# A change to a kernel

A Trainium2 kernel in raw Bass. Each change is traced through the code before it is run; then its result is given, and at the end why.

## The inputs

From the reference program:

~~~python
D_MODEL = 1024
BATCH = 1
SEQ = 512
DEPTH = 1
EPS = 1e-6
CONV_CH = 512
CONV_K = 31
N_HEADS = 8
HEAD_DIM = 64
ATT_W = N_HEADS * HEAD_DIM
N_IDX_HEADS = 4
IDX_DIM = 64
TOPK_MAX = 256
Q_BLOCK = 128
NUM_BUCKETS = 32
MAX_DISTANCE = 128
SSM_HEADS = 8
SSM_HEAD_DIM = 64
SSM_INNER = SSM_HEADS * SSM_HEAD_DIM
SSM_GROUPS = 2
SSM_STATE = 128
SSM_CONV_K = 4
SSM_XBC = SSM_INNER + 2 * SSM_GROUPS * SSM_STATE
CHUNK = 128
D_MIX = CONV_CH + ATT_W + SSM_INNER
COL_SIZES = [CONV_CH, CONV_CH,
             ATT_W, ATT_W, ATT_W,
             N_IDX_HEADS * IDX_DIM, IDX_DIM, N_IDX_HEADS,
             SSM_INNER, SSM_XBC, SSM_HEADS]
SPLITS = [int(v) for v in np.cumsum(COL_SIZES)[:-1]]
D_IN = int(sum(COL_SIZES))
D_FF = 2816
FFN_CONV_K = 3
kernel_name = "hybrid_conv_dsa_ssd_block"
_drawn_inputs = setup_inputs
def setup_inputs(seed: int = 0) -> dict:
    key = jax.random.key(seed)
    ks = jax.random.split(key, 24)
    f32 = jnp.float32
    nrm = lambda k, shape, scale: jax.random.normal(k, shape, f32) * scale
    gain = lambda k, shape: 1.0 + 0.05 * jax.random.normal(k, shape, f32)
    dt0 = jnp.exp(jax.random.uniform(ks[14], (DEPTH, SSM_HEADS), f32, math.log(1e-3), math.log(1e-1)))
    return {
        "x": jax.random.normal(ks[0], (BATCH, SEQ, D_MODEL), f32),
        "rel_bias": nrm(ks[1], (NUM_BUCKETS, N_HEADS), 0.1),
        "norm_mix_g": gain(ks[2], (DEPTH, D_MODEL)),
        "w_in": nrm(ks[3], (DEPTH, D_MODEL, D_IN), D_MODEL ** -0.5),
        "conv_dw_w": nrm(ks[4], (DEPTH, CONV_K, CONV_CH), CONV_K ** -0.5),
        "conv_dw_b": nrm(ks[5], (DEPTH, CONV_CH), 0.02),
        "conv_ln_g": gain(ks[6], (DEPTH, CONV_CH)),
        "conv_ln_b": nrm(ks[7], (DEPTH, CONV_CH), 0.02),
        "q_norm_g": gain(ks[8], (DEPTH, HEAD_DIM)),
        "k_norm_g": gain(ks[9], (DEPTH, HEAD_DIM)),
        "ssm_conv_w": nrm(ks[10], (DEPTH, SSM_CONV_K, SSM_XBC), SSM_CONV_K ** -0.5),
        "ssm_conv_b": nrm(ks[11], (DEPTH, SSM_XBC), 0.02),
        "dt_bias": dt0 + jnp.log(-jnp.expm1(-dt0)),
        "a_log": jnp.log(jax.random.uniform(ks[12], (DEPTH, SSM_HEADS), f32, 1.0, 16.0)),
        "d_skip": gain(ks[13], (DEPTH, SSM_HEADS)),
        "ssm_norm_g": gain(ks[15], (DEPTH, SSM_INNER)),
        "w_out": nrm(ks[16], (DEPTH, D_MIX, D_MODEL), D_MIX ** -0.5),
        "norm_ffn_g": gain(ks[17], (DEPTH, D_MODEL)),
        "w_up": nrm(ks[18], (DEPTH, D_MODEL, 2 * D_FF), D_MODEL ** -0.5),
        "ffn_conv_w": nrm(ks[19], (DEPTH, FFN_CONV_K, 2 * D_FF), FFN_CONV_K ** -0.5),
        "ffn_conv_b": nrm(ks[20], (DEPTH, 2 * D_FF), 0.02),
        "w_down": nrm(ks[21], (DEPTH, D_FF, D_MODEL), D_FF ** -0.5),
    }
def setup_inputs(seed=0):
    import zlib
    import numpy as np
    out = dict(_drawn_inputs(seed))
    spreads = {}
    factors = {'rel_bias': 7.377,
     'conv_dw_b': 4.379,
     'conv_ln_g': 2.891,
     'conv_ln_b': 8.0,
     'q_norm_g': 8.0,
     'k_norm_g': 8.0,
     'ssm_conv_b': 3.871,
     'd_skip': 4.747,
     'ffn_conv_b': 4.471}
    for name, (base, spread) in spreads.items():
        noise = np.random.default_rng([zlib.crc32(name.encode()), seed]).standard_normal(out[name].shape)
        drawn = base * np.exp(spread * noise) if base else spread * noise
        out[name] = __import__('jax').numpy.asarray(drawn.astype(out[name].dtype))
    for name, factor in factors.items():
        out[name] = (out[name] * factor).astype(out[name].dtype)
    return out
~~~

## The kernel

This version passes the check below. Parts that the changes do not touch are left out, as marked.

~~~python
from contextlib import ExitStack
import numpy as np
import concourse.bass as bass
from concourse import mybir
ALU = mybir.AluOpType
ACT = mybir.ActivationFunctionType
AX_X = mybir.AxisListType.X
F32 = mybir.dt.float32
F32R = mybir.dt.float32r
BF16 = mybir.dt.bfloat16
P = 128
SEQ, DM = 512, 1024
NT = SEQ // P
KD = DM // P
EPS = 1e-6
CONV_CH, CONV_K = 512, 31
NH, HD = 8, 64
NPAIR = NH // 2
NIH, ID = 4, 64
TOPK = 128
NBUCKET, MAXDIST = 32, 128
SH, SP_, SG, SK = 8, 64, 2, 4
D_FF, FK = 2816, 3
NF = D_FF // P
COLS = np.cumsum([0, CONV_CH, CONV_CH, 512, 512, 512, NIH * ID, ID, NIH, 512, 1024, SH])
C_CA, C_CG, C_Q, C_K, C_V, C_IQ, C_IK, C_IW, C_Z, C_XBC, C_DT = [int(v) for v in COLS[:-1]]
MASKED = -3.0e38
TAKEN = -3.3e38
NG = 640
R_CB, R_LG, R_LB, R_SW, R_SB, R_FB = 0, 4, 8, 12, 44, 52
R_QG, R_KG = 96, 97
N_ROW0 = 98
R_CW = N_ROW0
R_FW = R_CW + CONV_K * 4
N_PRM = R_FW + FK * 2 * NF
MIX_TILE = {"att": 4, "conv": 0, "ssm": 8}
CHUNKS = [("iq", 0)]
for what in "qkv":
    CHUNKS += [(what, 0), (what, 1)]
CHUNKS += [("conv", j) for j in range(4)] + [("xbc", j) for j in range(4)] + [("z", 0), ("z", 1)]
CHUNKS += [("out", (g, half)) for g in MIX_TILE for half in range(2)]
UP0 = len(CHUNKS)
CHUNKS += [("up", j) for j in range(NF)]
DN0 = len(CHUNKS)
CHUNKS += [("down", j) for j in range(NF // 2)]
NSLOT = 2
UNIT_AT = [2 * u for u in range(16)]
BF_CONSTS = 3
def bucket_onehot():
    n = np.maximum(511 - np.arange(NG), 0)
    nf = np.maximum(n, 1).astype(np.float32)
    half = NBUCKET // 2
    large = half + (np.log(nf / np.float32(half)) / np.float32(np.log(MAXDIST / half))
                    * np.float32(NBUCKET - half)).astype(np.int32)
    b = np.where(n < half, n, np.minimum(large, NBUCKET - 1))
    return (np.arange(NBUCKET)[:, None] == b[None, :]).astype(np.float32)
TOP_SLOTS = (9, 34)
DW_SLOTS = (38, 49, 69)
SSD_SLOTS = (67, 71, 76, 80)
DW_POOL = 1
POOL_COLS = 640
POOL_LO = [c for c in range(UP0) if CHUNKS[c] not in (("k", 1), ("v", 1))]
def turn_banks(b):
    return 1 if 2 * P * (b + 1) <= 512 else 2
def make_plan():
    slots = [[("mg", n // 4, n % 4)] for n in range(4 * UP0)]
    front = [[] for _ in slots]
    def put(n, *steps):
        slots[n] += steps
    fill = [[] for _ in slots]
    for c in range(1, UP0 + 1):
        fill[4 * c - 4].append(("hi", c))
        fill[4 * c - 3].append(("lo", c))
    def spread(steps, a, b):
        for i, st_ in enumerate(steps):
            fill[a + i * (b - a + 1) // len(steps)].append(st_)
    at = {c: 4 * n for n, c in enumerate(CHUNKS[:UP0])}
    put(2, ("ev", "iq", 0))
    put(3, ("small",), ("ev", "ik", 0), ("ev", "iq", 1))
    put(4, ("iwT",), ("dt", 0))
    put(6, ("dt", 1))
    put(8, ("dt", 2))
    for n, b in ((5, 1), (6, 2), (8, 3)):
        put(n, *[("idx", b, h) for h in range(NIH)])
    rounds = [(k, b, r) for r in range(TOPK // 8) for k in ("topmax", "topmark") for b in (1, 2, 3)]
    spread(rounds, *TOP_SLOTS)
    put(TOP_SLOTS[1] + 1, *[("sel", b) for b in (1, 2, 3)])
    put(1, ("gtab",))
    for h in range(NH):
        put(11 + h, ("tbias", h))
    for w, what in enumerate("qk"):
        n = at[(what, 1)]
        for t in range(NT):
            put(n + 1 + t, ("qkev", what, t))
        fill[n + 4].append(("qkms", what))
        front[n + 7].append(("qkn", what))
        put(n + 8, ("qkT", what, 0), ("qkT", what, 1))
        put(n + 9, ("qkT", what, 2), ("qkT", what, 3))
    for t in range(NT):
        put(at[("v", 1)] + 1 + t, ("ev", "v", t))
    a0 = at[("v", 1)] + 4
    for u in range(NT * NPAIR):
        b, hp = divmod(u, NPAIR)
        n = a0 + UNIT_AT[u]
        put(n, ("score", u, b, hp))
        front[n + 1].append(("logit", u, b, hp))
        front[n + 2].append(("share", u))
        for e in range(turn_banks(b)):
            put(n + 2 + e, ("turn", u, b, hp, e))
            front[n + 3 + e].append(("evT", u, b, e))
        n += 2 + turn_banks(b)
        put(n, ("pv", u, b, hp))
        if hp == NPAIR - 1:
            front[n + 1].append(("attout", b))
    for j in range(4):
        n = at[("conv", j)]
        put(n + 2, ("ev", "cg", j))
        put(n + 4, ("ev", "ca", j))
    for n in (1, 3):
        fill[at[("conv", n)] + 5] += [("glu", n - 1), ("glu", n)]
    d0, d1, d2 = DW_SLOTS
    spread([("dw", 0, i) for i in range(CONV_K)], d0, d1)
    spread([("dwp", DW_POOL, i) for i in range(1, CONV_K)], d0, d2 - 5)
    spread([("dw", DW_POOL, i) for i in range(CONV_K)], d0 + 1, d2 - 4)
    spread([("dw", j, i) for i in range(CONV_K) for j in (2, 3)], d1 + 1, d2)
    for t in range(NT):
        put(d2 + 1 + t // 2, ("ln", t))
        front[d2 + 2 + t // 2].append(("lnn", t))
    for j in range(4):
        put(d2 + 4 + j // 2, ("lnT", j))
    for m in range(8):
        n = at[("xbc", 0)] + 2 * m + 2
        put(n, ("xbase", m))
        put(n + 1, *[("xtap", m, i) for i in range(1, SK)])
    s0 = at[("z", 0)] + 2
    put(s0, ("silux",), ("cs",))
    put(s0 + 1, *[("xt", t) for t in range(NT)])
    for t in range(NT):
        put(at[("z", 1)] + 1 + t, ("ev", "z", t))
    put(at[("z", 1)] + 5, ("siluz",))
    for t, n in enumerate(SSD_SLOTS):
        put(n, ("csr", t))
        front[n + 1].append(("seg", t))
        put(n + 1, ("ssd", t))
        front[n + 2].append(("sct", t))
        put(n + 2, ("yd", t))
        front[n + 3].append(("ssdout", t))
        put(n + 3, ("ysq", t))
        put(n + 4, ("yms", t))
        front[n + 5].append(("yn", t))
        put(n + 5, ("yT", t))
        front[n + 6].append(("ssdT", t))
    for t in range(NT):
        put(at[("out", ("ssm", 0))] + 2 + t, ("sq2", t, 0))
    for c in range(at[("out", ("att", 0))], 4 * UP0 - 1):
        (g, half), t = CHUNKS[c // 4][1], c % 4
        put(c + 1, ("wo", g, half, t))
    last = 4 * UP0 - 1
    for t in range(NT - 1):
        put(last - 3 + t + 1, ("sq2", t, 1))
        if t < NT - 2:
            front[last - 3 + t + 2].append(("norm2", t))
            put(last - 3 + t + 2, ("h2", t))
            if t < NT - 3:
                put(last - 3 + t + 3, ("h2ev", t))
    return [step for parts in zip(front, slots, fill) for part in parts for step in part] + [
        ("wo", "ssm", 1, NT - 1), ("sq2", NT - 1, 1), ("norm2", NT - 2), ("h2", NT - 2),
        ("h2ev", NT - 3), ("norm2", NT - 1), ("h2", NT - 1), ("h2ev", NT - 2), ("h2ev", NT - 1)]
PLAN = [("norm", t) for t in range(NT)] + [("hi", 0), ("lo", 0)]
PLAN += [("wsplit",), ("prm",)] + make_plan()
def make_groups():
    acc, aux, out, step = [], [], [], {}
    n = n_out = 0
    def group(*key):
        nonlocal n
        acc.append(key)
        n += 1
        step[key] = n
    for s in PLAN:
        k = s[0]
        if k in ("prm", "tbias", "idx", "ln", "lnT", "qkT", "cs", "iwT", "yT"):
            aux.append(s)
        elif k == "score":
            aux += [("score", s[1], e) for e in range(2)]
        elif k == "turn":
            aux.append(("turn", s[1], s[4]))
        elif k in ("norm", "h2"):
# ... lines 188 to 240 left out
HIGH = []
# ... lines 242 to 244 left out
    elif s[0] in ("attout", "ssdT"):
# ... lines 246 to 249 left out
FFN_BANK = [(len(ACC) + i) % 4 for i in range(4)]
ROUND0 = [(len(ACC) + i) // 4 for i in range(4)]
RING = {}
for ring, groups, first, count in (("acc", ACC, 0, 4), ("aux", AUX, 4, 3), ("out", OUT, 7, 1)):
    for n, g in enumerate(groups):
        RING[g] = (ring, n, first + n % count, n // count)
DOWN_BANK = [7, 4, 5, 6] + FFN_BANK
DRAINS = [(len(ACC) + 3 - b) // 4 for b in range(4)]
DRAINS += [sum(RING[g][2] == b for g in AUX) for b in (4, 5, 6)] + [len(OUT)]
def build(nc, x, rel_bias, norm_mix_g, w_in, conv_dw_w, conv_dw_b, conv_ln_g, conv_ln_b, q_norm_g,
# ... lines 260 to 263 left out
    gdram = nc.dram_tensor("distance_table", (NH, NG), F32, kind="Internal").ap()
    with ExitStack() as ctx:
        base = (nc.sbuf_base + 63) // 64 * 64
        top = [base]
        def at(name, shape, dt, offset=None):
            size = (int(np.prod(shape[1:])) * (2 if dt == BF16 else 4) + 31) // 32 * 32
            if offset is None:
                offset = top[0]
                top[0] += size
            return nc.alloc_sbuf_tensor_at(name, shape, dt, offset=offset)
        def region(kb):
            o = top[0]
            top[0] += int(kb * 1024)
            return o
        K = 1024
# ... lines 279 to 284 left out
        prm = at("prm", [P, N_PRM], F32)
        st = at("stats", [P, 832], F32)
        wraw = at("w_raw", [P, NSLOT, 2048], F32)
        whi = at("w_hi", [P, NSLOT, 2048], F32R)
        wlo = at("w_lo", [P, NSLOT, 2048], F32R)
        hhi = at("h_hi", [P, KD, SEQ], F32R)
        hlo = at("h_lo", [P, KD, SEQ], F32R)
        r2 = region(16)
        mix0 = top[0]
        r1, r3, r4, r5, r6, r7, rs = (region(kb) for kb in (16, 16, 16, 10.5, 16, 16, 8))
        x_sb = at("x_in", [P, NT, DM], F32, r2)
        xn = at("x_normed", [P, NT, DM], F32, r6)
        rows = at("param_rows", [P, 4, P], F32, rs)
        gm_row = at("gm_row", [P, DM], F32, r3)
        ws_raw = at("small_raw", [P, KD, ID + 12], F32, r4)
        ws_hi = at("small_hi", [P, KD, ID + 12], F32R, r4 + 4608)
        ws_lo = at("small_lo", [P, KD, ID + 12], F32R, r4 + 9216)
        oneh = at("onehot_sb", [NBUCKET, NG], F32, r7)
        relb = at("relb", [NBUCKET, NH], F32, r7 + 2560)
        gsb = at("gsb", [NH, NG], F32, r7 + 3 * K)
        jrev = at("jrev", [P, P], F32, r7 + 6 * K)
        trev = at("trev", [P, NH, 512], F32, r6)
        tbias = at("tbias", [P, NH, 512], F32, r2)
        iqT = at("iqT", [P, 2, SEQ], F32, r3)
        ikT = at("ikT", [P, SEQ], F32, r3 + 4 * K)
        iwT = at("iwdtT", [P, SEQ], F32, rs + 2 * K)
        relu = at("relu", [P, 2, 512], F32, r3 + 6 * K)
        rank = at("rank", [P, 3, 512], F32, r3 + 10 * K)
        selm = at("sel_mask", [P, 256 + 384 + 512], BF16, r5 + 8 * K)
        ident_b = at("ident_bf", [P, P], BF16, r5 + 8 * K + 2304)
        sqs = at("sq", [P, 2, 512], F32, rs + 4 * K)
        neg_l = at("neg_l", [P, P], F32, r1)
# ... lines 317 to 357 left out
        MIX = {"att": (att_hi, att_lo), "conv": (conv_hi, conv_lo), "ssm": (ssm_hi, ssm_lo)}
        free = [0]
        def col(n):
            free[0] += n
            return st[:, free[0] - n:free[0]]
# ... lines 363 to 380 left out
        bank = [ctx.enter_context(nc.psum_tensor(f"bank{b}", [P, 512], F32)) for b in range(8)]
        def sem(name):
            return ctx.enter_context(nc.semaphore(name))
# ... lines 384 to 391 left out
        w_hi_ready, w_lo_ready = sem("w_hi_ready"), sem("w_lo_ready")
        pool_lo_ready = sem("pool_lo_ready")
        ws_hi_ready, ws_lo_ready = sem("ws_hi_ready"), sem("ws_lo_ready")
        acc_step, aux_done, out_done = sem("acc_step"), sem("aux_done"), sem("out_done")
        drained = [sem(f"drained{b}") for b in range(8)]
        dve_step, act_step, pool_step = sem("dve_step"), sem("act_step"), sem("pool_step")
        hi_evac = sem("hi_evac")
# ... lines 399 to 428 left out
        def ps(*key):
            return bank[RING[key][2]]
        def finished(eng, *key):
            ring, n = RING[key][:2]
            if ring in ("acc", "out"):
                eng.wait_ge(acc_step if ring == "acc" else out_done, STEP[key])
            else:
                eng.wait_ge(aux_done, n + 1)
        def evacuated(eng, *key):
            eng.wait_ge(drained[RING[key][2]], RING[key][3] + 1)
        def drain(ins, *key):
            ins.then_inc(drained[RING[key][2]], 1)
        def claim(eng, *key):
            if RING[key][3]:
                eng.wait_ge(drained[RING[key][2]], RING[key][3])
# ... lines 444 to 456 left out
        def part_lo(eng, c, ready):
            cols = slice(0, POOL_COLS) if ready is pool_lo_ready else \
                slice(POOL_COLS if c in POOL_LO else 0, 2048)
            eng.wait_ge(w_hi_ready, c + 1)
            slot = c % NSLOT
            eng.tensor_tensor(wlo[:, slot, cols], wraw[:, slot, cols],
                              whi[:, slot, cols].bitcast(F32), ALU.subtract).then_inc(ready, 1)
        @block.sync
        def _(sp):
            def load(c):
                what, i = CHUNKS[c]
                if c >= NSLOT:
                    sp.wait_ge(w_lo_ready, c - NSLOT + 1)
                    if c - NSLOT in POOL_LO:
                        sp.wait_ge(pool_lo_ready, POOL_LO.index(c - NSLOT) + 1)
                slot = wraw[:, c % NSLOT, :]
                done = w_landed[c % NSLOT]
# ... lines 474 to 501 left out
            def put_rows(r, v):
                sp.dma_start(rows[r % P:r % P + v.shape[0], r // P, :], v).then_inc(s_rows, 16)
            def vec(v):
                return v.rearrange("o (r c) -> (o r) c", c=P)
# ... lines 506 to 509 left out
            for c0, n, at_ in ((C_IK, ID, 0), (C_IW, NIH, ID), (C_DT, SH, ID + NIH)):
                sp.dma_start(ws_raw[:, :, at_:at_ + n], wsrc[:, :, c0:c0 + n]).then_inc(s_small, 16)
            sp.dma_start(oneh[:, :], onehot).then_inc(s_oneh, 16)
            sp.dma_start(relb[:, :], rel_bias).then_inc(s_oneh, 16)
            load(1)
            for w, v in enumerate((dt_bias, a_log, d_skip)):
# ... lines 516 to 531 left out
            for s in PLAN:
                if s[0] == "lo" and s[1] + NSLOT < UP0 + 2:
                    load(s[1] + NSLOT)
                elif s[0] == "gtab":
                    evacuated(sp, "gt", 0)
                    evacuated(sp, "gt", 1)
                    sp.dma_start(gdram, gsb[:, :]).then_inc(s_gout, 16)
                    sp.wait_ge(s_gout, 16)
                    finished(sp, "hT", NT - 1, 1)
# ... lines 541 to 550 left out
            with sp.Fori(0, NF // 2 - 1) as n:
                for s in range(2):
                    c = UP0 + 2 + s
                    sp.wait_ge(w_lo_ready, n * 2 + (c - NSLOT + 1))
                    dst = wraw[:, c % NSLOT, :].rearrange("p (k s n) -> p k s n", k=KD, s=2)
                    for v, c0 in enumerate((D_FF, 0)):
# ... lines 557 to 568 left out
        def _(pool):
            n_link = [0]
            def link(ins):
                n_link[0] += 1
                ins.then_inc(pool_step, 1)
                pool.wait_ge(pool_step, n_link[0])
# ... lines 575 to 583 left out
            link(pool.affine_select(out=neg_q[:, :], in_=neg_l[:, :], compare_op=ALU.is_ge,
                                    fill=MASKED, base=0, pattern=[[-1, P]], channel_multiplier=1))
            link(pool.affine_select(out=neg_l[:, :], in_=neg_l[:, :], compare_op=ALU.is_ge,
                                    fill=MASKED, base=0, pattern=[[1, P]], channel_multiplier=-1))
            pool.affine_select(out=jrev[:, :], in_=jrev[:, :], compare_op=ALU.not_equal, fill=1.0,
                               base=-(P - 1), pattern=[[1, P]], channel_multiplier=1)\
                .then_inc(s_const, 1)
            def inverse_root(out_, in_, ready):
                n = out_.free_size()
                pool.tensor_tensor(out_, in_, half_neg[:, 0:n], ALU.pow).then_inc(ready, 1)
            for s in PLAN:
                k = s[0]
                if k == "norm":
                    t = s[1]
                    pool.wait_ge(ms_ready, t + 1)
                    inverse_root(rstd[:, t:t + 1], ssq[:, t:t + 1], rstd_ready)
                elif k == "qkms":
                    which = "qk".index(s[1])
                    pool.wait_ge(qkms_ready, which + 1)
                    inverse_root(rqk[:, 32 * which:32 * which + 32],
                                 ssqk[:, 32 * which:32 * which + 32], rqk_ready)
                elif k == "dw" and s[1] == DW_POOL:
                    _, j, i = s
                    if i == 0:
# ... lines 608 to 615 left out
                elif k == "seg":
                    t = s[1]
                    if t == 0:
# ... lines 619 to 623 left out
                        pool.wait_ge(ecs_ready, 1)
                        pool.wait_ge(dw_taps[DW_POOL], CONV_K)
                    else:
                        finished(pool, "yd", t - 1)
# ... lines 628 to 632 left out
                    def per_head(ap):
                        return ap.unsqueeze(2).to_broadcast([P, SH, SP_])
# ... lines 635 to 652 left out
        def _(act):
            n_link = [0]
            def link(ins):
                n_link[0] += 1
                ins.then_inc(act_step, 1)
                act.wait_ge(act_step, n_link[0])
            def high(out_, in_):
                act.activation(out_, in_, ACT.Copy).then_inc(hi_evac, 1)
            def take(dst, *key):
                finished(act, *key)
                drain(act.activation(dst, ps(*key)[:, :], ACT.Copy), *key)
            def split_hi(c):
                act.wait_ge(w_landed[c % NSLOT], 32 * (c // NSLOT + 1))
                if c >= NSLOT:
                    act.wait_ge(acc_step, STEP[("chunk", c - NSLOT)])
                act.activation(whi[:, c % NSLOT, :], wraw[:, c % NSLOT, :], ACT.Copy)\
                    .then_inc(w_hi_ready, 1)
            act.dma_start(gm_row[:, :], norm_mix_g.to_broadcast([P, DM])).then_inc(s_gm, 16)
            act.wait_ge(s_const, 1)
            act.activation(warm[:, 0:1], half_neg[:, 0:1], ACT.Square)
            def norm_hi(dst, key, t):
                for g in range(2):
                    finished(act, key, t, g)
                    high(dst[:, 4 * g:4 * g + 4, P * t:P * t + P],
                         ps(key, t, g)[:, :].rearrange("p (k q) -> p k q", k=4))
            for s in PLAN:
                k = s[0]
                if k == "prm":
                    finished(act, "prm")
                    drain(act.activation(prm[:, :], ps("prm")[:, 0:N_PRM], ACT.Copy), "prm")
                elif k == "gtab":
                    for i in range(2):
                        finished(act, "gt", i)
                        n = 512 if i == 0 else NG - 512
                        drain(act.activation(gsb[:, 512 * i:512 * i + n], ps("gt", i)[0:NH, 0:n],
                                             ACT.Copy), "gt", i)
                elif k == "norm":
                    t = s[1]
                    act.wait_ge(s_x[t], 16)
                    act.activation(xn[:, t, :], x_sb[:, t, :], ACT.Square,
                                   accum_out=ssq[:, t:t + 1]).then_inc(ssq_ready, 1)
                    if t:
                        norm_hi(hhi, "hT", t - 1)
                elif k == "wsplit":
                    norm_hi(hhi, "hT", NT - 1)
                    act.wait_ge(s_small, 48)
                    act.activation(ws_hi[:, :, :], ws_raw[:, :, :], ACT.Copy).then_inc(ws_hi_ready, 1)
                elif k == "ev":
                    _, what, i = s
                    if what == "ik":
                        finished(act, "ik", 0)
                        for lo_ in (0, ID):
                            link(act.activation(ikT[lo_:lo_ + ID, :], ps("ik", 0)[0:ID, :],
                                                ACT.Copy))
                        drain(act.activation(iwT[ID:ID + 12, :], ps("ik", 0)[ID:ID + 12, :],
                                             ACT.Copy), "ik", 0)
                        continue
                    dst = {"iq": iqT, "v": v_tok, "z": z_tok, "cg": u_acc, "ca": u_in}.get(what)
                    take(dst[:, i, :], what, i)
# ... lines 712 to 728 left out
                elif k == "idx":
                    _, b, h = s
                    i = (b - 1) * NIH + h
                    W = P * (b + 1)
# ... lines 733 to 757 left out
                    act.activation(xbcT[:, m, :], ps("xbc", m)[:, :], ACT.Identity,
                                   bias=prm[:, R_SB + m:R_SB + m + 1],
                                   scale=prm[:, R_SW + 24 + m:R_SW + 25 + m])\
# ... lines 761 to 777 left out
                elif k == "share":
                    u = s[1]
                    W = P * (u // NPAIR + 1)
# ... lines 781 to 785 left out
                elif k == "evT":
                    _, u, b, e = s
                    W = P * (b + 1)
# ... lines 789 to 828 left out
                elif k == "ysq":
                    t = s[1]
                    act.wait_ge(yg_ready, t + 1)
                    if t == 0:
                        act.wait_ge(dw_taps[DW_POOL], CONV_K)
                    act.activation(dump[:, :], yb[:, :], ACT.Square,
                                   accum_out=yss[:, t:t + 1]).then_inc(yss_ready, 1)
# ... lines 836 to 840 left out
                elif k == "dwp":
# ... lines 842 to 847 left out
                    act.activation(tapped[i % 2][:, 0:SEQ - i], u_in[:, j, 0:SEQ - i], ACT.Copy,
                                   scale=prm[:, c:c + 1]).then_inc(dwp_ready, 1)
                elif k == "sq2":
                    _, t, half = s
# ... lines 852 to 869 left out
            with act.Fori(0, NF // 2) as n:
                for s in range(2):
                    c = UP0 + s + 1
                    act.wait_ge(w_landed[c % NSLOT], n * 32 + 32 * (c // NSLOT + 1))
                    if s == 0:
                        act.wait_ge(acc_step, n * 4 + STEP0)
                    else:
                        act.wait_ge(acc_step, n * 4 + STEP0 + 2)
                    act.activation(whi[:, c % NSLOT, :], wraw[:, c % NSLOT, :], ACT.Copy)\
                        .then_inc(w_hi_ready, 1)
                    act.wait_ge(gg_ready, n * 2 + (s + 1))
                    for v in range(2):
                        act.wait_ge(acc_step, n * 4 + STEP0 + 2 * s + v + 1)
                        tile = n * 2 + (s + (NF if v == 0 else 0))
                        act.activation(fbuf[:, 2 * s + v, :],
# ... lines 885 to 896 left out
        def _(dve):
            n_link = [0]
            def link(ins):
                n_link[0] += 1
                ins.then_inc(dve_step, 1)
                dve.wait_ge(dve_step, n_link[0])
            def wait_high(key):
                dve.wait_ge(hi_evac, HIGH.index(key) + 1)
            def norm_lo(key, t):
                for g in range(2):
                    dve.wait_ge(hi_evac, HIGH.index((key, t, g)) + 1)
                    c = (slice(None), slice(4 * g, 4 * g + 4), slice(P * t, P * t + P))
                    drain(dve.tensor_tensor(hlo[c], ps(key, t, g)[:, :]
                                            .rearrange("p (k q) -> p k q", k=4),
                                            hhi[c].bitcast(F32), ALU.subtract), key, t, g)
            for s in PLAN:
                k = s[0]
                if k == "norm":
                    t = s[1]
                    c = ssq[:, t:t + 1]
                    dve.wait_ge(ssq_ready, t + 1)
                    dve.tensor_scalar(c, c, 1.0 / DM, EPS, ALU.mult, ALU.add).then_inc(ms_ready, 1)
                    if t == 0:
                        dve.wait_ge(s_gm, 16)
                    dve.wait_ge(rstd_ready, t + 1)
                    dve.scalar_tensor_tensor(out=xn[:, t, :], in0=x_sb[:, t, :],
                                             scalar=rstd[:, t:t + 1], in1=gm_row[:, :],
                                             op0=ALU.mult, op1=ALU.mult).then_inc(xn_ready, 1)
                    if t:
                        norm_lo("hT", t - 1)
                elif k == "wsplit":
                    norm_lo("hT", NT - 1)
                    dve.tensor_scalar(ident_b[:, :], ident[:, :], 1.0, None, ALU.mult)\
                        .then_inc(bf_ready, 1)
                    dve.tensor_scalar(neg_qb[:, :], neg_q[:, :], 1.0, None, ALU.mult)\
                        .then_inc(bf_ready, 1)
                    dve.tensor_scalar(neg_lb[:, :], neg_l[:, :], 1.0, None, ALU.mult)\
                        .then_inc(bf_ready, 1)
                    dve.wait_ge(ws_hi_ready, 1)
                    dve.tensor_tensor(ws_lo[:, :, :], ws_raw[:, :, :], ws_hi[:, :, :].bitcast(F32),
                                      ALU.subtract).then_inc(ws_lo_ready, 1)
# ... lines 938 to 980 left out
                elif k == "idx":
                    _, b, h = s
                    i = (b - 1) * NIH + h
                    W = P * (b + 1)
# ... lines 985 to 1007 left out
                elif k == "sel":
                    b = s[1]
                    W = P * (b + 1)
                    dve.wait_ge(top_step[b], 2 * (TOPK // 8))
                    dve.tensor_scalar(selm[:, SEL0[b]:SEL0[b] + W], rank[:, b - 1, 0:W],
                                      0.5 * (MASKED + TAKEN), MASKED, ALU.is_gt, ALU.mult)\
# ... lines 1014 to 1027 left out
                elif k == "qkn":
# ... lines 1029 to 1031 left out
                    for t in range(NT):
                        v3 = tok[:, t, :].rearrange("p (h c) -> p h c", h=NH)
                        c = 32 * w + NH * t
                        dve.tensor_tensor(v3, v3, rqk[:, c:c + NH].unsqueeze(2)
                                          .to_broadcast([P, NH, HD]), ALU.mult).then_inc(qkn_ready, 1)
                elif k == "logit":
                    _, u, b, hp = s
                    W = P * (b + 1)
# ... lines 1040 to 1070 left out
                        out=xbcT[:, m, i:], in0=ps("xbc", m)[:, 0:SEQ - i], scalar=prm[:, c:c + 1],
# ... lines 1072 to 1156 left out
                elif k == "sq2":
                    _, t, half = s
                    c = ssq2[:, t, 0:1]
                    dve.wait_ge(ssq2_ready, SQ2.index(s) + 1)
                    if half == 0:
                        dve.tensor_scalar(c, c, 1.0 / DM, EPS, ALU.mult, ALU.add)\
# ... lines 1163 to 1179 left out
                elif k == "lnn":
                    t = s[1]
                    dve.wait_ge(lnr_ready, t + 1)
                    for j in range(4):
                        dve.wait_ge(dw_taps[j], CONV_K)
                    drain(dve.tensor_scalar(u_tok[:, t, :], ps("ln", t)[:, :], mv[:, t, 0:1],
                                            lnr[:, t:t + 1], ALU.subtract, ALU.mult), "ln", t)
# ... lines 1187 to 1205 left out
            with dve.Fori(0, NF // 2) as n:
                for s in range(2):
                    c = UP0 + s + 1
                    dve.wait_ge(w_hi_ready, n * 2 + (c + 1))
                    dve.tensor_tensor(wlo[:, c % NSLOT, :], wraw[:, c % NSLOT, :],
                                      whi[:, c % NSLOT, :].bitcast(F32), ALU.subtract)\
                        .then_inc(w_lo_ready, 1)
                    for v in range(2):
                        dve.wait_ge(f_ready, n * 4 + (2 * s + v + 1))
# ... lines 1215 to 1238 left out
            for t in range(NT):
                for half in range(2):
                    i = 2 * t + half
                    dve.wait_ge(acc_step, STEP[("chunk", len(CHUNKS) - 2)] + i + 1)
                    dve.tensor_tensor(y_out[:, i, :], bank[DOWN_BANK[i]][:, :],
                                      x2[:, t, 512 * half:512 * half + 512], ALU.add)\
                        .then_inc(y_ready, 1)
        @block.tensor
        def _(pe):
            def product(o, terms, first=True, last=True):
                n = len(terms)
                for i, (whi_, wlo_, mhi, mlo) in enumerate(terms):
                    for q, (a, b) in enumerate(((whi_, mhi), (whi_, mlo), (wlo_, mhi))):
                        ins = pe.matmul(o, a, b, start=first and i == 0 and q == 0,
                                        stop=last and i == n - 1 and q == 2)
                return ins
            def turn(o, in_):
                n = in_.shape[0]
                return pe.transpose(o, in_, ident[0:n, 0:n])
            def channels(c, v, o, ks):
                h, l = (w[:, c % NSLOT, :].rearrange("p (k s n) -> p k s n", k=KD, s=2)
                        for w in (whi, wlo))
                return product(o, [(h[:, kk, v], l[:, kk, v], hhi[:, kk, :], hlo[:, kk, :])
                                   for kk in ks], first=ks[0] == 0, last=ks[-1] == KD - 1)
            def turn_norm(src, key, t):
                for g in range(2):
                    if key == "h2T":
                        pe.wait_ge(x2n_ready, 2 * t + g + 1)
                    claim(pe, key, t, g)
                    for kk in range(4):
                        ins = turn(ps(key, t, g)[:, P * kk:P * kk + P],
                                   src[:, t, P * (4 * g + kk):P * (4 * g + kk) + P])
                    ins.then_inc(aux_done, 1)
            for s in PLAN:
                k = s[0]
                if k == "norm":
                    if s[1] == 0:
                        pe.wait_ge(s_const, 1)
# ... lines 1277 to 1289 left out
                elif k == "small":
                    pe.wait_ge(ws_lo_ready, 1)
                    claim(pe, "ik", 0)
                    product(ps("ik", 0)[0:ID + 12, :],
                            [(ws_hi[:, kk, :], ws_lo[:, kk, :], hhi[:, kk, :], hlo[:, kk, :])
                             for kk in range(KD)]).then_inc(aux_done, 1)
                elif k == "iwT":
                    evacuated(pe, "ik", 0)
# ... lines 1298 to 1303 left out
                elif k == "gtab":
                    pe.wait_ge(s_oneh, 32)
                    for i in range(2):
                        claim(pe, "gt", i)
                        n = 512 if i == 0 else NG - 512
                        pe.matmul(ps("gt", i)[0:NH, 0:n], relb[:, :], oneh[:, 512 * i:512 * i + n],
                                  start=True, stop=True).then_inc(aux_done, 1)
                elif k == "mg":
                    _, c, q = s
                    what, i = CHUNKS[c]
                    if q == 0:
                        pe.wait_ge(w_lo_ready, c + 1)
                        if c in POOL_LO:
                            pe.wait_ge(pool_lo_ready, POOL_LO.index(c) + 1)
                    if c == 0 and q == 0:
                        for t in range(NT):
                            for g in range(2):
                                evacuated(pe, "hT", t, g)
                    if what in ("iq", "xbc", "conv"):
                        key = ("cg" if q < 2 else "ca", i) if what == "conv" else \
                            (what, 2 * i + q // 2)
                        if q % 2 == 0:
                            claim(pe, *key)
                        ks = range(4 * (q % 2), 4 * (q % 2) + 4)
                        ins = channels(c, q // 2, ps(*key)[:, :], ks)
                        if q % 2:
                            ins.then_inc(acc_step, 1)
                        continue
                    w_h, w_l = (w[:, c % NSLOT, :].rearrange("p (k n) -> p k n", k=4)
                                for w in (whi, wlo))
                    whole = what == "out"
                    if whole:
# ... lines 1336 to 1354 left out
                    if whole or i == 1 or q == 3:
                        ins.then_inc(acc_step, 1)
                elif k == "tbias":
                    pe.wait_ge(s_trev, 16)
# ... lines 1359 to 1361 left out
                elif k == "idx":
# ... lines 1363 to 1367 left out
                    pe.matmul(ps(*s)[:, 0:P * (b + 1)], iqT[r, h // 2, P * b:P * b + P],
                              ikT[r, 0:P * (b + 1)], start=True, stop=True).then_inc(aux_done, 1)
                elif k == "qkT":
                    tok = q_tok if s[1] == "q" else k_tok
                    pe.wait_ge(qkn_ready, NT * ("qk".index(s[1]) + 1))
                    claim(pe, *s)
                    for t in range(NT):
                        ins = turn(ps(*s)[:, P * t:P * t + P], tok[:, t, P * s[2]:P * s[2] + P])
                    ins.then_inc(aux_done, 1)
                elif k == "score":
# ... lines 1378 to 1380 left out
                    W = P * (b + 1)
# ... lines 1382 to 1390 left out
                    for e in range(2):
                        r = slice(HD * e, HD * e + HD)
                        pe.matmul(ps("score", u, e)[:, 0:W], qT[r, hp, P * b:P * b + P],
                                  kT[r, hp, 0:W], start=False, stop=True).then_inc(aux_done, 1)
                elif k == "turn":
                    _, u, b, hp, bank_ = s
                    W = P * (b + 1)
# ... lines 1398 to 1493 left out
                elif k == "ln":
                    for j in range(4):
                        pe.wait_ge(dw_taps[j], CONV_K)
                    claim(pe, *s)
                    for j in range(4):
# ... lines 1499 to 1510 left out
            with pe.Fori(0, NF // 2) as n:
                for s in range(2):
                    c = UP0 + s
                    pe.wait_ge(w_lo_ready, n * 2 + (c + 1))
                    for v in range(2):
                        i = 2 * s + v
                        pe.wait_ge(drained[FFN_BANK[i]], n + ROUND0[i])
                        channels(c, v, bank[FFN_BANK[i]][:, :], range(KD)).then_inc(acc_step, 1)
            for j in range(NF // 2):
                c = DN0 + j
                pe.wait_ge(w_lo_ready, c + 1)
                pe.wait_ge(glo_ready, 2 * j + 3)
                w_h, w_l = (w[:, c % NSLOT, :].rearrange("p (k n) -> p k n", k=2)
                            for w in (whi, wlo))
                for t in range(NT):
                    q = slice(P * t, P * t + P)
                    for half in range(2):
# ... lines 1528 to 1535 left out
                        if j == NF // 2 - 1 or (t, half) == (NT - 1, 1):
                            ins.then_inc(acc_step, 1)
_INS = ["x", "rel_bias", "norm_mix_g", "w_in", "conv_dw_w", "conv_dw_b", "conv_ln_g", "conv_ln_b",
        "q_norm_g", "k_norm_g", "ssm_conv_w", "ssm_conv_b", "dt_bias", "a_log", "d_skip",
        "ssm_norm_g", "w_out", "norm_ffn_g", "w_up", "ffn_conv_w", "ffn_conv_b", "w_down"]
def kernel(**inputs):
    import concourse.bacc as bacc
    from concourse.bass_utils import run_bass_kernel_spmd
    nc = bacc.Bacc("TRN2", target_bir_lowering=False, num_devices=1)
    arrays = {f"in_{n}": np.ascontiguousarray(inputs[n]) for n in _INS}
    arrays["in_onehot"] = bucket_onehot()
    args = [nc.dram_tensor(n, a.shape, mybir.dt.from_np(a.dtype), kind="ExternalInput").ap()
            for n, a in arrays.items()]
    out = nc.dram_tensor("out_x", (1, SEQ, DM), F32, kind="ExternalOutput").ap()
    build(nc, *args, out)
    r = run_bass_kernel_spmd(nc, [arrays], core_ids=[0])
    return r.results[0]["out_x"]
~~~

## The check

Each version is built for the chip and then run in the instruction-level simulator with its race detector on. The run must end, and the outputs must be finite and agree with the reference within bounds. A version can fail by a data race, a semaphore race, a deadlock, NaN or inf, wrong values, a read of memory that it has not written, or a refusal by the build. The simulator fills memory that was never written with NaN and refuses most reads of bytes that still belong to an earlier tile.

## Change 1, to the kernel above

~~~diff
--- before.py
+++ after.py
@@ -34,17 +34,18 @@
 R_FW = R_CW + CONV_K * 4
 N_PRM = R_FW + FK * 2 * NF
 MIX_TILE = {"att": 4, "conv": 0, "ssm": 8}
-CHUNKS = [("iq", 0)]
+CHUNKS = [("iq", 0), ("conv", 0), ("conv", 1)]
 for what in "qkv":
     CHUNKS += [(what, 0), (what, 1)]
-CHUNKS += [("conv", j) for j in range(4)] + [("xbc", j) for j in range(4)] + [("z", 0), ("z", 1)]
+CHUNKS += [("conv", 2), ("conv", 3)] + [("xbc", j) for j in range(4)] + [("z", 0), ("z", 1)]
 CHUNKS += [("out", (g, half)) for g in MIX_TILE for half in range(2)]
 UP0 = len(CHUNKS)
 CHUNKS += [("up", j) for j in range(NF)]
 DN0 = len(CHUNKS)
 CHUNKS += [("down", j) for j in range(NF // 2)]
 NSLOT = 2
-UNIT_AT = [2 * u for u in range(16)]
+PE_MASK = LOGIT = SEGACT = True
+UNIT_AT = [0, 1, 2, 3, 4, 6, 7, 9, 11, 13, 15, 17, 19, 21, 23, 25]
 BF_CONSTS = 3
 def bucket_onehot():
     n = np.maximum(511 - np.arange(NG), 0)
@@ -54,12 +55,13 @@
                     * np.float32(NBUCKET - half)).astype(np.int32)
     b = np.where(n < half, n, np.minimum(large, NBUCKET - 1))
     return (np.arange(NBUCKET)[:, None] == b[None, :]).astype(np.float32)
-TOP_SLOTS = (9, 34)
-DW_SLOTS = (38, 49, 69)
-SSD_SLOTS = (67, 71, 76, 80)
-DW_POOL = 1
+TOP_SLOTS = {1: (9, 36), 2: (9, 42), 3: (9, 48)}
+DW_SLOTS = [(15, 44), (14, 52), (42, 66), (46, 69)]
+LN_SLOT = 69
+SSD_SLOTS = (66, 70, 74, 78)
+DW_POOL = 0
 POOL_COLS = 640
-POOL_LO = [c for c in range(UP0) if CHUNKS[c] not in (("k", 1), ("v", 1))]
+POOL_LO = []
 def turn_banks(b):
     return 1 if 2 * P * (b + 1) <= 512 else 2
 def make_plan():
@@ -75,16 +77,16 @@
         for i, st_ in enumerate(steps):
             fill[a + i * (b - a + 1) // len(steps)].append(st_)
     at = {c: 4 * n for n, c in enumerate(CHUNKS[:UP0])}
-    put(2, ("ev", "iq", 0))
-    put(3, ("small",), ("ev", "ik", 0), ("ev", "iq", 1))
+    put(2, ("prm",))
+    put(3, ("ev", "iq", 0), ("ev", "iq", 1), ("small",), ("ev", "ik", 0))
     put(4, ("iwT",), ("dt", 0))
     put(6, ("dt", 1))
     put(8, ("dt", 2))
     for n, b in ((5, 1), (6, 2), (8, 3)):
         put(n, *[("idx", b, h) for h in range(NIH)])
-    rounds = [(k, b, r) for r in range(TOPK // 8) for k in ("topmax", "topmark") for b in (1, 2, 3)]
-    spread(rounds, *TOP_SLOTS)
-    put(TOP_SLOTS[1] + 1, *[("sel", b) for b in (1, 2, 3)])
+    for b in (1, 2, 3):
+        spread([(k, b, r) for r in range(TOPK // 8) for k in ("topmax", "topmark")], *TOP_SLOTS[b])
+        fill[TOP_SLOTS[b][1]].append(("sel", b))
     put(1, ("gtab",))
     for h in range(NH):
         put(11 + h, ("tbias", h))
@@ -98,7 +100,7 @@
         put(n + 9, ("qkT", what, 2), ("qkT", what, 3))
     for t in range(NT):
         put(at[("v", 1)] + 1 + t, ("ev", "v", t))
-    a0 = at[("v", 1)] + 4
+    a0 = at[("v", 1)] + 2
     for u in range(NT * NPAIR):
         b, hp = divmod(u, NPAIR)
         n = a0 + UNIT_AT[u]
@@ -116,13 +118,12 @@
         n = at[("conv", j)]
         put(n + 2, ("ev", "cg", j))
         put(n + 4, ("ev", "ca", j))
-    for n in (1, 3):
-        fill[at[("conv", n)] + 5] += [("glu", n - 1), ("glu", n)]
-    d0, d1, d2 = DW_SLOTS
-    spread([("dw", 0, i) for i in range(CONV_K)], d0, d1)
-    spread([("dwp", DW_POOL, i) for i in range(1, CONV_K)], d0, d2 - 5)
-    spread([("dw", DW_POOL, i) for i in range(CONV_K)], d0 + 1, d2 - 4)
-    spread([("dw", j, i) for i in range(CONV_K) for j in (2, 3)], d1 + 1, d2)
+        fill[(n if j else at[("conv", 1)]) + 5].append(("glu", j))
+        a, b = DW_SLOTS[j]
+        spread([("dw", j, i) for i in range(CONV_K)], a, b)
+        if j == DW_POOL:
+            spread([("dwp", j, i) for i in range(1, CONV_K)], a - 1, b - 1)
+    d2 = LN_SLOT
     for t in range(NT):
         put(d2 + 1 + t // 2, ("ln", t))
         front[d2 + 2 + t // 2].append(("lnn", t))
@@ -137,7 +138,7 @@
     put(s0 + 1, *[("xt", t) for t in range(NT)])
     for t in range(NT):
         put(at[("z", 1)] + 1 + t, ("ev", "z", t))
-    put(at[("z", 1)] + 5, ("siluz",))
+    put(at[("z", 1)] + 4, ("siluz",))
     for t, n in enumerate(SSD_SLOTS):
         put(n, ("csr", t))
         front[n + 1].append(("seg", t))
@@ -166,8 +167,9 @@
     return [step for parts in zip(front, slots, fill) for part in parts for step in part] + [
         ("wo", "ssm", 1, NT - 1), ("sq2", NT - 1, 1), ("norm2", NT - 2), ("h2", NT - 2),
         ("h2ev", NT - 3), ("norm2", NT - 1), ("h2", NT - 1), ("h2ev", NT - 2), ("h2ev", NT - 1)]
-PLAN = [("norm", t) for t in range(NT)] + [("hi", 0), ("lo", 0)]
-PLAN += [("wsplit",), ("prm",)] + make_plan()
+PLAN = [("sqx", 0), ("norm", 0), ("sqx", 1), ("sqx", 2), ("norm", 1), ("sqx", 3), ("hTev", 0),
+        ("norm", 2), ("hTev", 1), ("norm", 3), ("hTev", 2), ("hi", 0), ("hTev", 3), ("lo", 0),
+        ("wsplit",)] + make_plan()
 def make_groups():
     acc, aux, out, step = [], [], [], {}
     n = n_out = 0
@@ -299,10 +301,10 @@
         ws_raw = at("small_raw", [P, KD, ID + 12], F32, r4)
         ws_hi = at("small_hi", [P, KD, ID + 12], F32R, r4 + 4608)
         ws_lo = at("small_lo", [P, KD, ID + 12], F32R, r4 + 9216)
-        oneh = at("onehot_sb", [NBUCKET, NG], F32, r7)
-        relb = at("relb", [NBUCKET, NH], F32, r7 + 2560)
-        gsb = at("gsb", [NH, NG], F32, r7 + 3 * K)
-        jrev = at("jrev", [P, P], F32, r7 + 6 * K)
+        oneh = at("onehot_sb", [NBUCKET, NG], F32, r5)
+        relb = at("relb", [NBUCKET, NH], F32, r5 + 2560)
+        gsb = at("gsb", [NH, NG], F32, r5 + 3 * K)
+        jrev = at("jrev", [P, P], F32, r5 + 6 * K)
         trev = at("trev", [P, NH, 512], F32, r6)
         tbias = at("tbias", [P, NH, 512], F32, r2)
         iqT = at("iqT", [P, 2, SEQ], F32, r3)
@@ -593,7 +595,7 @@
                 pool.tensor_tensor(out_, in_, half_neg[:, 0:n], ALU.pow).then_inc(ready, 1)
             for s in PLAN:
                 k = s[0]
-                if k == "norm":
+                if k == "sqx":
                     t = s[1]
                     pool.wait_ge(ms_ready, t + 1)
                     inverse_root(rstd[:, t:t + 1], ssq[:, t:t + 1], rstd_ready)
@@ -686,15 +688,14 @@
                         n = 512 if i == 0 else NG - 512
                         drain(act.activation(gsb[:, 512 * i:512 * i + n], ps("gt", i)[0:NH, 0:n],
                                              ACT.Copy), "gt", i)
-                elif k == "norm":
+                elif k == "sqx":
                     t = s[1]
                     act.wait_ge(s_x[t], 16)
                     act.activation(xn[:, t, :], x_sb[:, t, :], ACT.Square,
                                    accum_out=ssq[:, t:t + 1]).then_inc(ssq_ready, 1)
-                    if t:
-                        norm_hi(hhi, "hT", t - 1)
+                elif k == "hTev":
+                    norm_hi(hhi, "hT", s[1])
                 elif k == "wsplit":
-                    norm_hi(hhi, "hT", NT - 1)
                     act.wait_ge(s_small, 48)
                     act.activation(ws_hi[:, :, :], ws_raw[:, :, :], ACT.Copy).then_inc(ws_hi_ready, 1)
                 elif k == "ev":
@@ -911,21 +912,22 @@
                                             hhi[c].bitcast(F32), ALU.subtract), key, t, g)
             for s in PLAN:
                 k = s[0]
-                if k == "norm":
+                if k == "sqx":
                     t = s[1]
                     c = ssq[:, t:t + 1]
                     dve.wait_ge(ssq_ready, t + 1)
                     dve.tensor_scalar(c, c, 1.0 / DM, EPS, ALU.mult, ALU.add).then_inc(ms_ready, 1)
+                elif k == "norm":
+                    t = s[1]
                     if t == 0:
                         dve.wait_ge(s_gm, 16)
                     dve.wait_ge(rstd_ready, t + 1)
                     dve.scalar_tensor_tensor(out=xn[:, t, :], in0=x_sb[:, t, :],
                                              scalar=rstd[:, t:t + 1], in1=gm_row[:, :],
                                              op0=ALU.mult, op1=ALU.mult).then_inc(xn_ready, 1)
-                    if t:
-                        norm_lo("hT", t - 1)
+                elif k == "hTev":
+                    norm_lo("hT", s[1])
                 elif k == "wsplit":
-                    norm_lo("hT", NT - 1)
                     dve.tensor_scalar(ident_b[:, :], ident[:, :], 1.0, None, ALU.mult)\
                         .then_inc(bf_ready, 1)
                     dve.tensor_scalar(neg_qb[:, :], neg_q[:, :], 1.0, None, ALU.mult)\
@@ -1260,6 +1262,14 @@
                         for w in (whi, wlo))
                 return product(o, [(h[:, kk, v], l[:, kk, v], hhi[:, kk, :], hlo[:, kk, :])
                                    for kk in ks], first=ks[0] == 0, last=ks[-1] == KD - 1)
+            def first_pass(w, h, first, last):
+                w = w[:, 0, :].rearrange("p (k s n) -> p k s n", k=KD, s=2)
+                for v in range(2):
+                    for kk in range(KD):
+                        ins = pe.matmul(ps("iq", v)[:, :], w[:, kk, v], h[:, kk, :],
+                                        start=first and kk == 0, stop=last and kk == KD - 1)
+                    if last:
+                        ins.then_inc(acc_step, 1)
             def turn_norm(src, key, t):
                 for g in range(2):
                     if key == "h2T":
@@ -1311,14 +1321,26 @@
                 elif k == "mg":
                     _, c, q = s
                     what, i = CHUNKS[c]
+                    if c == 0:
+                        if q == 0:
+                            pe.wait_ge(w_hi_ready, 1)
+                            pe.wait_ge(hi_evac, HIGH.index(("hT", NT - 1, 1)) + 1)
+                            first_pass(whi, hhi, True, False)
+                        elif q == 1:
+                            for t in range(NT):
+                                for g in range(2):
+                                    evacuated(pe, "hT", t, g)
+                            first_pass(whi, hlo, False, False)
+                        elif q == 2:
+                            pe.wait_ge(w_lo_ready, 1)
+                            if c in POOL_LO:
+                                pe.wait_ge(pool_lo_ready, 1)
+                            first_pass(wlo, hhi, False, True)
+                        continue
                     if q == 0:
                         pe.wait_ge(w_lo_ready, c + 1)
                         if c in POOL_LO:
                             pe.wait_ge(pool_lo_ready, POOL_LO.index(c) + 1)
-                    if c == 0 and q == 0:
-                        for t in range(NT):
-                            for g in range(2):
-                                evacuated(pe, "hT", t, g)
                     if what in ("iq", "xbc", "conv"):
                         key = ("cg" if q < 2 else "ca", i) if what == "conv" else \
                             (what, 2 * i + q // 2)
~~~

### Trace

1. Hunks in order.
 - CHUNKS puts conv 0 and 1 at positions 1 and 2.
 - UNIT_AT gets a new spacing. TOP_SLOTS becomes per block. DW_SLOTS, LN_SLOT, SSD_SLOTS and DW_POOL=0 are set, and POOL_LO is emptied.
 - `prm` moves to slot 2 and both `ev iq` to slot 3. `sel` is per block, a0 is `at[("v",1)] + 2`, and `glu`/`dw`/`dwp`/`siluz` slots change.
 - PLAN gains `sqx` and `hTev`.
 - `oneh`, `relb`, `gsb`, `jrev` move from r7 to r5.
 - Pool, Activation and Vector branches follow the new names. PE gains `first_pass` for chunk 0 (banks 0 and 1, `acc_step`).

2. Chunk positions: iq 0, conv 1-2, q 3-4, k 5-6, v 7-8, conv 9-10, xbc 11-14, z 15-16, out 17-22. UP0 stays 23. The group count stays equal, so FFN_BANK and ROUND0 do not move. `PE_MASK`, `LOGIT`, `SEGACT` have no printed reader.

3. Front of the plan. Activation writes `ssq` and the dump `xn[t]` in `sqx`, and increments `ssq_ready`. Vector waits t+1 and increments `ms_ready`. Pool waits t+1 and increments `rstd_ready`. Vector `norm` then waits `rstd_ready` t+1 before overwriting `xn[t]`. That chain orders the dump before the overwrite. Each `sqx` t precedes `norm` t, so no engine waits on its own later step.

4. Could the aux ring lock? hT takes groups 0-7 on three banks. Norm 2 uses groups 4 and 5, which need groups 1 and 2 drained. Group 2 is drained by `hTev` 1, which Vector runs after norm 2. Vector norm 2 waits only for rstd, and Activation `hTev` 1 needs PE norm 1, whose groups 2 and 3 need at most group 0 drained. Norm 3 (groups 6, 7) needs 3 and 4, drained by `hTev` 1 and 2; Vector reaches norm 3 without PE. No cycle. HIGH's filling is partly left out; hT groups come in order t=0..3 under either `norm` or `hTev`.

5. `first_pass`. q=0 waits `w_hi_ready` 1 and `hi_evac` for (hT,3,1), so `whi` slot 0 and all of `hhi` are written. q=1 waits every hT drain, which covers `hlo`. q=2 waits `w_lo_ready` 1, covering `wlo`. Start is set once per bank at kk=0 of the first pass, so the later two passes accumulate. `acc_step` goes up for v=0 then v=1, giving 2, matching two iq groups. Both are round 0, so `claim` would not wait anyway. The view `(k s n)` with `w[:, kk, v]` is that of `channels`. The three products are the same three.

6. Weight slots with POOL_LO empty. `part_lo` takes `slice(0, 2048)` for every c on Vector. PE and sync skip the pool wait by `if c in POOL_LO`. `load` is partly left out. `wraw` reuse is closed by `w_lo_ready`, since the subtraction comes after the high copy. Pool's `lo` branch is not shown; the old list already excluded two chunks.

7. `prm` at slot 2: aux order becomes gt0, gt1, prm (8, 9, 10), generated from PLAN. `rows` (rs, 2 KiB) is not under `iwT` at rs+2K. The parameters' first readers shown are `dw` and later steps. `dt` at slot 4 follows too, its code being left out.

8. ACC ring. iq n=0,1; cg0..ca1 n=2..5; q n=6..9. q3 (slot 15) reuses bank 1 after ca1, evacuated at slot 12. cg1 (slot 8) needs iq 0, evacuated at slot 3. k3 (slot 23) needs q3, taken at 20. cg2 (slot 36) needs v0, taken at 33; cg3 (slot 40) needs v2, at 35. All refer backward.

9. r5 bytes: `oneh` 0-2560, `relb` from 2560 (32 B), `gsb` 3072-5632, `jrev` 6144-6656; `selm` begins at 8192 and `ident_b` ends at 10752 = 10.5 KiB. No mutual overlap. `jrev` serves `tbias` up to slot 18. The other tenants of r5's first 8 KiB are left out. If they are attention scratch, the first write is behind `tbias` on PE; matmuls complete in program order, as the Trainium skill's TensorE page states.

10. Convolution. glu 0 and 1 at fill 13, glu 2 at 41, glu 3 at 45; `dw` starts at 15, 14, 42, 46. `dwp` i sits at 13+i, and `dw` 0,i at 14+i for i≥1. A two-deep `tapped` needs `dw` i-2 first, and that is at 12+i or, for i=2, earlier in fill 15. Last taps: slot 69 for j=3; `ln` at 70 waits for all `dw_taps`. The address of `tapped` is left out, though it is now live from slot 14.

11. Top-k and masks. Each block has 32 steps, with topmax and topmark alternating; `sel` waits `top_step[b]` 32. sel falls at 36, 42, 48; the first scores of blocks 1-3 are at 38, 45, 53. Backward again. `rank` stays live until 48.

12. Attention with spacing 1: does a reused aux bank cycle? Groups s0a s0b s1a s1b t0 s2a s2b t1 s3a. t0 needs s0b (logit 0, front 35); s2a and s2b need logit 1 (front 36) while score 2 is in slots 36; t1 (slot 37) needs evT 0, front 37. No cycle. evT u+1 follows turn u+1, placed after pv u in the same slot, so even one transposed buffer is safe. Is the logit buffer safe? Score u+1 now precedes turn u, so order through PE holds only at distance two: turn u precedes score u+2 (both slot n+2, u first). That suffices for two buffers. The lines choosing the buffer are left out, so this stays a risk.

13. Bank 7: attout of block 0 is front 41, and pv 4 is in slots 41, after it. The last pv is slot 63, attout 64, before csr at 66. `xt` at 63 comes after that pv.

14. SSD: csr 66, 70, 74, 78; silux 62, xt 63. `siluz` at 68 is appended after the last `ev z`; ssdout 0 is front 69. ssdT 3 is front 84, and out ssm 0 begins at 84. `seg` 0 waits `dw_taps[0]` at CONV_K, whose steps end by slot 44.

15. Weighing: no printed line gives a fault. The riskiest new access is the early chunk 0 matmul on `hhi`, closed by `pe.wait_ge(hi_evac, HIGH.index(("hT", NT - 1, 1)) + 1)`. Remaining doubt lies in unshown addresses and logit buffers, where a data race would be the form. The forecast is a pass.

Verdict before the run: it passes the check (chance of passing: 76 in 100).

### Result

The version passed the check. It also gave the right result on a Trainium2 chip.

## Why change 1 passed

A near version deadlocked:

~~~text
DeadlockException: Deadlock detected!
simulate(): machine quiescent with 12 timeline(s) still parked — deadlock:
  Core 0: ACT waits for DVE, DVE waits for ACT.
  The program has branches, so an instruction said to be still to come may never run.
  Core 0: ACT is stuck at I-1076 (EventSemaphore, just before kernel.py:835): yg_ready (Sem175) is 0 and must be >= 1. DVE I-2128 (TensorTensor, kernel.py:1120) would add 1, but DVE is stuck at it; 3 more instructions would add to it.
  Core 0: DVE is stuck at I-2128 (TensorTensor, kernel.py:1120): z_ready (Sem171) is 0 and must be >= 1. ACT I-1099 (Activation, kernel.py:770) would add 1, but comes 17 instructions after I-1076, where ACT is stuck.
[cut]
~~~

From that version to this one:

~~~diff
--- before.py
+++ after.py
@@ -59,5 +59,5 @@
 DW_SLOTS = [(15, 44), (14, 52), (42, 66), (46, 69)]
 LN_SLOT = 69
-SSD_SLOTS = (64, 68, 72, 76)
+SSD_SLOTS = (66, 70, 74, 78)
 DW_POOL = 0
 POOL_COLS = 640
@@ -139,5 +139,5 @@
     for t in range(NT):
         put(at[("z", 1)] + 1 + t, ("ev", "z", t))
-    put(at[("z", 1)] + 5, ("siluz",))
+    put(at[("z", 1)] + 4, ("siluz",))
     for t, n in enumerate(SSD_SLOTS):
         put(n, ("csr", t))
~~~

The tightest order is between `siluz`, `ssdout` and `ysq` at t = 0. From the message, Vector's blocked TensorTensor needs `z_ready` 1, and Activation's `ysq` needs `yg_ready` 1. Activation must therefore reach the increment of `z_ready` before it stops at `act.wait_ge(yg_ready, t + 1)`.

`("z", 1)` is chunk 16, slot 64. In the near version `put(n + 3, ("ysq", t))` with n = 64 gives slot 67, while `siluz` stood at 64 + 5 = 69. Activation stopped at `ysq`. Vector I-2128, likely in `ssdout` at front 67, needed I-1099, 17 instructions past I-1076. Neither could move.

Here `SSD_SLOTS = (66, 70, 74, 78)` puts `ssdout` 0 at front 69 and `ysq` 0 in slot 69, while `put(at[("z", 1)] + 4, ("siluz",))` puts `siluz` in slot 68, after `ev z` 3. Activation meets `siluz` first.

By the plan order, the slot shift alone would also clear this pair: `siluz` is put into slot 69 before `ysq`. Moving only `siluz` to 68 would not, since `ysq` was at 67. Neither half was run alone.

The deciding rule comes from the code and the message: each engine executes its PLAN steps in order, so a wait met before the step that leads to its increment closes a cycle.

The trace in hindsight. The forecast was right. Step 14 holds the deciding numbers: `siluz` at 68 "is appended after the last `ev z`; ssdout 0 is front 69". It stops short of the actual closure: it places neither `ysq` 0 at slot 69 nor names the `z_ready` and `yg_ready` cycle. Step 15 names chunk 0's matmul as the riskiest access instead, so the tightest place went unranked.

Step 4 has one false reason: Vector does not reach norm 3 "without PE". PLAN puts `hTev` 0 and `hTev` 1 before norm 3, and their `norm_lo` waits on `hi_evac`, which follows PE's transposes of norms 0 and 1. Its conclusion stands, since those transposes need at most group 0 drained, by `hTev` 0. Steps 6, 9, 10 and 12 left unshown lines open: `load`, other tenants of r5, the address of `tapped` and the logit buffer choice. The pass of the race-checked run settles these for the simulator, and the chip run gave the right result. Step 13's account of bank 7 also rested on unshown group lines.

To carry over. When a static plan shared by in-order engines moves one pipeline's slots earlier, place every producer step it depends on against each blocking wait of the same engine, including order within a slot; here `siluz` must come before `ysq` 0 on Activation.
